# A change to a kernel

A Trainium2 kernel in raw Bass. Each change is traced through the code before it is run; then its result is given, and at the end why.

## The inputs

From the reference program:

~~~python
D_MODEL = 1024
BATCH = 1
SEQ = 1024
DEPTH = 1
DEC_BATCH = 1
DEC_SEQ = 32
PAST_LEN = 1024
CHUNK = 64
SSM_WIDTH = D_MODEL // 2
SSM_GROUP_CH = 16
SSM_GROUPS = SSM_WIDTH // SSM_GROUP_CH
SSM_STATE = 64
POOL_WIDTH = D_MODEL // 2
POOL_WINDOWS = (2, 4, 8, 16)
POOL_GROUPS = len(POOL_WINDOWS)
POOL_GROUP_CH = POOL_WIDTH // POOL_GROUPS
POOL_OUT_CH = D_MODEL // POOL_GROUPS
POOL_HIST = max(POOL_WINDOWS) - 1
IN_WIDTH = SSM_WIDTH + POOL_WIDTH + 2 * D_MODEL
D_FF = -(-8 * D_MODEL // (3 * 256)) * 256
RMS_EPS = 1e-6
A_RE_MAX = -1e-4
kernel_name = "s5_pool_gated_hybrid_stream_step"
~~~

The reference program's inputs, by name, type and shape:

~~~text
x_prompt: float32 [1, 1024, 1024]
x_sample: float32 [1, 32, 1024]
state_ssm_re: float32 [1, 1, 32, 64]
state_ssm_im: float32 [1, 1, 32, 64]
state_pool: float32 [1, 1, 15, 512]
g_mix: float32 [1, 1024]
w_in: float32 [1, 1024, 3072]
ssm_a_re: float32 [1, 32, 64]
ssm_a_im: float32 [1, 32, 64]
ssm_log_dt: float32 [1, 32]
ssm_b_re: float32 [1, 32, 64, 16]
ssm_b_im: float32 [1, 32, 64, 16]
ssm_c_re: float32 [1, 32, 16, 64]
ssm_c_im: float32 [1, 32, 16, 64]
ssm_d: float32 [1, 32, 16]
w_glu_a: float32 [1, 512, 1024]
w_glu_b: float32 [1, 512, 1024]
pool_w: float32 [1, 4, 128, 256]
pool_scale: float32 [1, 1024]
w_out: float32 [1, 1024, 1024]
g_ffn: float32 [1, 1024]
w_ffn_gate: float32 [1, 1024, 2816]
w_ffn_up: float32 [1, 1024, 2816]
w_ffn_down: float32 [1, 2816, 1024]
g_final: float32 [1024]
~~~

## The kernel

This version passes the check below. Parts that the changes do not touch are left out, as marked.

~~~python
from contextlib import ExitStack
import numpy as np
import concourse.bass as bass
from concourse import mybir
from concourse.alu_op_type import AluOpType as ALU
F32 = mybir.dt.float32
F32R = mybir.dt.float32r
I32 = mybir.dt.int32
ACT = mybir.ActivationFunctionType
ds = bass.ds
P = 128
D = 1024
SEQ, DEC = 1024, 32
T = SEQ + DEC
KD = D // P
# ... lines 16 to 18 left out
KS = W_SSM // P
G, H, NS = 32, 16, 64
PAIRS = G // 2
L = 8
NC = T // L
NCP = SEQ // L
NCG = NC + 1
SLOTS = NCG + 1
SEG, STEPS = 8, NCP // 8
WINDOWS = (2, 4, 8, 16)
HIST = 15
# ... lines 30 to 32 left out
XT_SLOTS = 4
SLAB = 8 * P
# ... lines 35 to 44 left out
S_FFN, T_FFN = 36, 48
S_DOWN, T_DOWN = 40, 52
T_LAST = T_DOWN + 8
HALF = T // 2
HB = HALF // 2
KH = KD // 2
PIECE = KH * P
N_LOOP = (FCH - 3) // 2
B11, T1, T2, B21, T3, B22, T4 = range(7)
MADE = (B11, T1, T3, T2, B21, B22, T4)
LOWS = (B11, T1, T2, B21, T3, B22, T4)
S_COPY, P5_COPY, U2_COPY, U3_COPY = 1, 2, 3, 4
C11, C22, C12, C21 = 1, 2, 3, 4
ORDER = (B11, T1, T2, B21, T3, B22, T4)
OUT_PAIRS = KD // 2
CHUNKS = ((0, 384), (384, 384), (768, 288))
def hybrid_layer(nc, t_in, t_out):
    ctx = ExitStack()
    with ctx:
        def sb(name, shape, dt=F32, stack=ctx):
            return stack.enter_context(nc.sbuf_tensor(name, shape, dt))
        def overlay(*tensors):
            with ExitStack() as stack:
                return [sb(n, s, d, stack) for n, s, d in tensors]
        def sem(name):
            return ctx.enter_context(nc.semaphore(name))
# ... lines 71 to 74 left out
        stage = sb("stage", [P, 2, SLAB])
        w_hi = sb("w_hi", [P, 2, SLAB], F32R)
        w_lo = sb("w_lo", [P, 2, SLAB], F32R)
# ... lines 78 to 91 left out
        U, S, TO, CA, W, UT, pl_hi, pl_lo, gate_t = overlay(
# ... lines 93 to 100 left out
        (xs,) = overlay(("xs", [P, KD, T], F32))
        _, WT = overlay(("pad1", [P, G * NCG], F32), ("WT", [P, 2, PAIRS, P], F32))
        q_space = G * NCG + 2 * PAIRS * SLOTS
        _, tmp_a, _, tmp_b = overlay(("pad2", [P, q_space], F32), ("tmp_a", [P, PAIRS * 9 * H], F32),
                                     ("pad3", [P, G * P - PAIRS * 9 * H + 2 * PAIRS * 9 * H], F32),
                                     ("tmp_b", [P, PAIRS * 9 * H], F32))
        ut_at = q_space + G * P + 2 * PAIRS * 9 * H + 2 * PAIRS * P
        w_at = q_space + G * P + 2 * PAIRS * 9 * H
        _, x_t = overlay(("pad17", [P, w_at], F32), ("x_t", [P, XT_SLOTS, D], F32))
        diag, rstd_u = overlay(("diag", [P, TT, P], F32), ("rstd_u", [P, L, NCG], F32))
        _, gate0 = overlay(("pad24", [P, q_space + PAIRS * 9 * H], F32), ("gate0", [P, T], F32))
        _, gate1 = overlay(("pad25", [P, w_at + PAIRS * 9 * H], F32), ("gate1", [P, T], F32))
        _, gate_s = overlay(("pad26", [P, ut_at], F32), ("gate_s", [P, 2, T], F32))
        _, UP, sum_a, sum_b = overlay(("pad5", [P, ut_at], F32), ("UP", [P, T + 2 * HIST], F32),
                                      ("sum_a", [P, T + 2 * HIST], F32), ("sum_b", [P, T + 2 * HIST], F32))
        pl_at = ut_at + KS * L * NCG
        _, b_raw, prm, CT, BD = overlay(
            ("pad6", [P, pl_at], F32), ("b_raw", [P, 2, PAIRS, H], F32), ("prm", [P, 3, PAIRS], F32),
            ("CT", [P, 2, PAIRS, H], F32), ("BD", [P, 2, PAIRS, 2 * H], F32))
        _, BB, PW, pt, skip_k, K_sb = overlay(
            ("pad18", [P, pl_at + 2 * T], F32), ("BB", [P, 2, PAIRS, H], F32), ("PW", [P, 2, L + 1, PAIRS], F32),
            ("pt", [P, 30, PAIRS], F32), ("skip_k", [2 * H, PAIRS * H], F32), ("K_sb", [2 * H, PAIRS, P], F32))
        _, CA_st = overlay(("pad7", [P, w_at], F32), ("CA_st", [P, G, P], F32))
        _, S_st = overlay(("pad19", [P, w_at - 2 * PAIRS * 9 * H], F32), ("S_st", [P, G, NCG], F32))
        n_fill = 6 * (SEG - 1) * (STEPS - 1)
        _, sc_a, sc_b = overlay(("pad20", [P, pl_at + 4 * T], F32), ("sc_a", [P, n_fill], F32), ("sc_b", [P, n_fill], F32))
        y_hi, y_lo = overlay(("y_hi", [P, KS, T], F32R), ("y_lo", [P, KS, T], F32R))
        _, YT = overlay(("pad9", [P, q_space], F32), ("YT", [P, KS, L, NCG], F32))
        _, ge_a, ge_b, ge_c = overlay(("pad10", [P, q_space + KS * L * NCG], F32), ("ge_a", [P, 2, L * NCG], F32),
                                      ("ge_b", [P, 2, L * NCG], F32), ("ge_c", [P, 2, T], F32))
# ... lines 131 to 137 stand in the diff
                  for name, dt in (("m_last", F32R), ("m_last_raw", F32))]
        _, out_sq, out_sum = overlay(("pad33", [P, q_space + 2 * KD * T + 2 * KH * HALF], F32), ("out_sq", [P, T], F32),
                                     ("out_sum", [P, PIECE], F32))
        hT, _, hg, = overlay(
            ("hT", [P, KD, T], F32), ("pad14", [P, q_space - KD * T], F32), ("hg", [P, KD, 2, T], F32R))
        hg_hi, hg_lo = hg[:, :, 0, :], hg[:, :, 1, :]
        _, sq, sq_sum = overlay(("pad34", [P, q_space + 2 * KD * T], F32), ("sq", [P, 2, T], F32), ("sq_sum", [P, T], F32))
        lo_at = 7 * T
        tail_at = q_space + 2 * KD * T
        tail_at = 2 * KD * T + q_space + 2 * KD * T
        sq_five = sq[:, :, :].rearrange("p a t -> p (a t)")[:, 0:5 * 384].rearrange("p (j c) -> p j c", j=5)
        base.close()
        f_hi, f_lo, f_g, f_s, f_u = overlay(
            ("f_hi", [P, 2, T], F32R), ("f_lo", [P, 2, T], F32R), ("f_g", [P, T], F32), ("f_s", [P, T], F32),
            ("f_u", [P, T], F32))
        f_h = f_u
        m_rest = [overlay((name, [P, 2, 4, KH, HALF], dt))[0] for name, dt in (("m_rest", F32R), ("m_rest_raw", F32))]
        _, gs, part = overlay(("pad15", [P, 4 * T], F32), ("gs", [P, 2, T], F32), ("part", [P, 2, HALF], F32))
        _, raw_a = overlay(("pad22", [P, lo_at], F32), ("raw_a", [P, 18, HALF], F32))
        _, low_a = overlay(("pad27", [P, lo_at], F32), ("low_a", [P, 18, HALF], F32R))
        _, raw_b, sum1 = overlay(("pad28", [P, tail_at], F32), ("raw_b", [P, 10, HALF], F32), ("sum1", [P, PIECE], F32))
        _, low_b = overlay(("pad29", [P, tail_at], F32), ("low_b", [P, 10, HALF], F32R))
        hg_at = 2 * KD * T + q_space
        _, op_hi, pair_y = overlay(("pad30", [P, hg_at], F32), ("op_hi", [P, 28, HALF], F32R), ("pair_y", [P, 2, SLAB], F32))
        _, f2_hi, f2_lo, w2_hi, _, w2_lo = overlay(
            ("pad31", [P, hg_at], F32), ("f2_hi", [P, 2, T], F32R), ("f2_lo", [P, 2, T], F32R),
            ("w2_hi", [P, 2, SLAB], F32R), ("pad32", [P, 2 * T - 2 * SLAB], F32), ("w2_lo", [P, 2, SLAB], F32R))
        (diag2,) = overlay(("diag2", [P, TT, P], F32))
        _, diag3 = overlay(("pad23", [P, 4 * T], F32), ("diag3", [P, 3, P], F32))
# ... lines 167 to 199 left out
            ap, k0 = [h for h in halves(low_a, low_b, j) if h[1] <= k][-1]
            return op_hi[:, 4 * j + k, :], ap[:, k - k0, :]
        def raw_tile(j, k):
            ap, k0 = [h for h in halves(raw_a, raw_b, j) if h[1] <= k][-1]
            return ap[:, k - k0, :]
        def m_piece(j, k):
            if j in (B11, T1):
                return [b[:, (B11, T1).index(j), :, k, :] for b in m_early]
            if j == T4:
                return [b[:, :, k, :] for b in m_last]
            return [b[:, :, (B21, B22, T2, T3).index(j), k, :] for b in m_rest]
        def m_high(j, k):
            return m_piece(j, k)[0][:, 0, :]
        def m_low(j, k):
            return m_piece(j, k)[0][:, 1, :]
        def m_raw(j, k):
# ... lines 216 to 222 stand in the diff
            return ap.rearrange("p (b t) -> p b t", b=2)
        sum2 = a8pow[:, :, :, :].rearrange("p a s q -> p (a s q)")
        pair_x = stage
        pairs_at = (pair_x, pair_y)
        w_hi4 = w_hi[:, :, :].rearrange("p s (h c) -> p (s h) c", h=2)
        w_lo4 = w_lo[:, :, :].rearrange("p s (h c) -> p (s h) c", h=2)
        part_s, part_u = part[:, 0, :], part[:, 1, :]
        part_5, part_g = rstd_row[:, 0:HALF], rstd_row[:, HALF:T]
        def raw_piece(st, m, h):
            return pairs_at[st][:, m, h * PIECE:(h + 1) * PIECE]
        def product_raw(st, i):
            return (raw_piece(st, 0, 0), sum1[:, :], sum2, raw_piece(st, 0, 1), raw_piece(st, 0, 0), raw_piece(st, 0, 1),
                    raw_piece(st, 1, 1))[i]
        def out_part(p, m, h):
            return (pair_z if p == 1 else pair_x)[:, m, h * PIECE:(h + 1) * PIECE]
        def out_raw(p, i):
            a11, a12, a22 = out_part(p, 0, 0), out_part(p, 0, 1), out_part(p, 1, 1)
            return (a11, out_sum[:, :], sum2, a12, a11, a12, a22)[i]
        def out_early(i):
            return early[:, i // 2, i % 2 * HALF:(i % 2 + 1) * HALF]
# ... lines 243 to 278 left out
        pooled_ready, pooled_hi, pooled_lo = sem("pooled_ready"), sem("pooled_hi"), sem("pooled_lo")
        gate_out, gate_in = [sem("gate_out0"), sem("gate_out1")], [sem("gate_in0"), sem("gate_in1")]
        gp_sig, mp_out = sem("gp_sig"), [sem("mp_out0"), sem("mp_out1")]
        s_stacked, ca_stacked = sem("s_stacked"), sem("ca_stacked")
        v_half, v_turn, v_evac, s_ready, y_turn, y_evac, st_evac = (
            sem("v_half"), sem("v_turn"), sem("v_evac"), sem("s_ready"), sem("y_turn"), sem("y_evac"), sem("st_evac"))
        y_out_dram, yt_in = sem("y_out_dram"), [sem(f"yt_in{n}") for n in range(KS)]
        y_sq, y_arg, y_sig, y_val, y_hi_ready, y_lo_ready = (
            sem("y_sq"), sem("y_arg"), sem("y_sig"), sem("y_val"), sem("y_hi_ready"), sem("y_lo_ready"))
        gs_sig, b_sig, mp_in, merged_ready, m_hi_ready, m_lo_ready = (
            sem("gs_sig"), sem("b_sig"), [sem("mp_in0"), sem("mp_in1")], sem("merged_ready"),
            sem("m_hi_ready"), sem("m_lo_ready"))
        ss_turned, hg_hi_ready, hg_lo_ready, sq_ready, sq_used = (
            sem("ss_turned"), sem("hg_hi_ready"), sem("hg_lo_ready"), sem("sq_ready"), sem("sq_used"))
        fs_ready, fh_ready, f_hi_ready, f_lo_ready = (
            sem("fs_ready"), sem("fh_ready"), sem("f_hi_ready"), sem("f_lo_ready"))
# ... lines 295 to 301 stand in the diff
        pair_in, sums_ready = [sem("pair_in0"), sem("pair_in1")], sem("sums_ready")
        piece_hi, piece_lo = sem("piece_hi"), sem("piece_lo")
        prod_done, copied, c_taken, down_added = sem("prod_done"), sem("copied"), sem("c_taken"), sem("down_added")
        sig_ready, sig_used, q_ready, q_hi, q_lo = (
            sem("sig_ready"), sem("sig_used"), sem("q_ready"), sem("q_hi"), sem("q_lo"))
        y_scaled, y_stored = sem("y_scaled"), sem("y_stored")
        small_out = sem("small_out")
        xt_in = [sem(f"xt_in{k}") for k in range(KD)]
        w_in = t_in["w_in"][0].rearrange("(k p) n -> p k n", p=P)
        w_a = t_in["w_glu_a"][0].rearrange("(k p) n -> p k n", p=P)
        w_b = t_in["w_glu_b"][0].rearrange("(k p) n -> p k n", p=P)
        w_o = t_in["w_out"][0].rearrange("(k p) n -> p k n", p=P)
        w_g = t_in["w_ffn_gate"][0].rearrange("(k p) n -> p k n", p=P)
        w_u = t_in["w_ffn_up"][0].rearrange("(k p) n -> p k n", p=P)
        w_d = t_in["w_ffn_down"][0].rearrange("(k p) n -> p k n", p=P)
        pool_w = t_in["pool_w"][0]
# ... lines 318 to 334 left out
        def _(sp):
            def slab(s, slot, pieces):
                if not (isinstance(s, int) and s < 2):
                    sp.wait_ge(lo_ready, s - 1)
                for i, (dst, src) in enumerate(pieces):
# ... lines 340 to 454 left out
            def load_out(p):
                for m in range(2):
                    if p == 0:
                        sp.wait_ge(lo_ready, S_GLU + KD)
                    elif p == 1:
                        sp.wait_ge(evac_done, T_GLU + 15)
                    elif p == 2:
                        sp.wait_ge(out_lo, 6 + m)
                    else:
                        sp.wait_ge(out_lo, 20 + m)
                    dst = pair_z if p == 1 else pair_x
# ... lines 466 to 478 left out
            for f in range(2):
                if f == 0:
                    sp.wait_ge(out_lo, 7 * OUT_PAIRS - 1)
                slab(S_FFN + 2 * f, 0, [(slab3(0), w_g[:, :, f * P:(f + 1) * P])])
                if f == 0:
                    sp.wait_ge(out_lo, 7 * OUT_PAIRS)
# ... lines 485 to 496 left out
            sp.wait_ge(tile_done, T_FFN + 4)
# ... lines 498 to 528 left out
        def _(pe):
            def tile(t, banks, slot, terms, hi, lo, ready=None, between=None):
                if not (isinstance(t, int) and t < 2):
                    pe.wait_ge(evac_done, t - 1)
                for i, (col, k) in enumerate(terms):
                    if ready is not None:
                        pe.wait_ge(ready, k + 1)
                    for step, (w, x) in enumerate(((w_hi, hi), (w_hi, lo), (w_lo, hi))):
# ... lines 537 to 611 left out
            def turn_v():
                pe.wait_ge(u_in, 16 * L)
                pe.wait_ge(w_evac, 8)
                for r in range(ROUNDS):
# ... lines 616 to 619 left out
                    for i, pr in enumerate(round_pairs(r)):
# ... lines 621 to 623 left out
            def turn_y():
# ... lines 625 to 629 left out
                for r in range(12):
# ... lines 631 to 633 left out
                    for i, pr in enumerate(prs):
# ... lines 635 to 676 left out
                    out = aux[:, tt // 4, (tt % 4) * P:(tt % 4 + 1) * P] if tt < 8 else bank_a[:, 2, 384:384 + DEC]
                    mm = pe.matmul(out, ones[0:tok(tt), :], diag2[0:tok(tt), tt, 0:tok(tt)], start=True, stop=True)
                if i == 2:
                    mm.then_inc(row_ready, 1)
            def out_product(p, i, q):
                j, slot, out = ORDER[i], (7 * p + i) % 4, couple(q)
                pe.wait_ge(out_lo, 7 * p + i + 1)
                for k in range(KH):
                    if p == 0:
                        pe.wait_ge(m_lo_ready, m_count(j, k))
                    for step, (w, x) in enumerate(((w_hi4, m_high), (w_hi4, m_low), (w_lo4, m_high))):
                        for b in range(2):
                            mm = pe.matmul(out[:, b, :], w[:, slot, k * P:(k + 1) * P], x(j, k)[:, b * HB:(b + 1) * HB],
                                           start=(i in (0, 1, 3) and k == 0 and step == 0), stop=(k == KH - 1 and step == 2),
                                           skip_group_check=True)
                mm.then_inc(out_done, 1)
# ... lines 693 to 724 stand in the diff
            def tile_by_blocks():
                pe.wait_ge(lo_ready, S_FFN + 4)
                pe.wait_ge(evac_done, T_FFN + 2)
                for b in range(3):
                    for k in range(KD):
                        for step, (w, x) in enumerate(((w_hi, hg_hi), (w_hi, hg_lo), (w_lo, hg_hi))):
                            mm = pe.matmul(bank_b[:, b, 0:BLK], w[:, 1, k * P:(k + 1) * P], x[:, k, b * BLK:(b + 1) * BLK],
                                           start=(k == 0 and step == 0), stop=(k == KD - 1 and step == 2))
                    mm.then_inc(up_block if b < 2 else tile_done, 1)
            tile_by_blocks()
            def down_first(n, r):
                if n % 4 == 0 and r == 0:
                    pe.wait_ge(lo_ready, S_DOWN + 1 + n // 4)
                if r == 0:
                    pe.wait_ge(evac_done, T_DOWN + n - 1)
                col = (4 * r + n % 4) * P
                for step, (w, x) in enumerate(((w_hi, f_hi), (w_hi, f_lo), (w_lo, f_hi))):
# ... lines 742 to 747 left out
            def product(j, slot, q, first, fresh=False):
                out = couple(q)
                if fresh:
                    pe.wait_ge(op_hi_ready, MADE.index(j) + 1)
                    for step, (w, is_low) in enumerate(((w_hi4, 0), (w_lo4, 0), (w_hi4, 1))):
                        if is_low:
                            pe.wait_ge(op_lo_ready, LOWS.index(j) + 1)
                        for k in range(KH):
                            x = op_tile(j, k)[is_low]
                            for b in range(2):
                                mm = pe.matmul(out[:, b, :], w[:, slot, k * P:(k + 1) * P], x[:, b * HB:(b + 1) * HB],
                                               start=(first and k == 0 and step == 0), stop=(k == KH - 1 and step == 2),
# ... lines 760 to 762 left out
                for k in range(KH):
                    hi, lo = op_tile(j, k)
                    for step, (w, x) in enumerate(((w_hi4, hi), (w_hi4, lo), (w_lo4, hi))):
                        for b in range(2):
                            mm = pe.matmul(out[:, b, :], w[:, slot, k * P:(k + 1) * P], x[:, b * HB:(b + 1) * HB],
                                           start=(first and k == 0 and step == 0), stop=(k == KH - 1 and step == 2),
                                           skip_group_check=True)
                mm.then_inc(prod_done, 1)
            def pair(p, f, s0, banks, free, fresh=False):
                qa, qb, qc = banks
                for i, j in enumerate((B11, T1, T2, B21, T3, B22, T4)):
# ... lines 774 to 783 left out
            def down(p, f, s0, d, n):
                if n == 0:
                    pe.wait_ge(c_taken, 4 * p + C11)
                elif n == 1:
# ... lines 788 to 792 left out
                for r in range(2):
                    slot = (s0 + 2 * (n // 4) + r) % 4
                    for step, (w, x) in enumerate(((w_hi4, f_hi), (w_hi4, f_lo), (w_lo4, f_hi))):
# ... lines 796 to 822 left out
            def last_down(i, f):
# ... lines 824 to 826 left out
                for r in range(2):
                    col = r * 4 * P + (n % 4) * P
                    for step, (w, x) in enumerate(((wh, hi), (wh, lo), (wl, hi))):
# ... lines 830 to 878 left out
        def _(act):
            def split(s, slot, landed, done, cols=SLAB, to=w_hi, freed=None):
                act.wait_ge(stage_in[slot], landed)
                if freed is not None:
                    act.wait_ge(out_done, freed)
                if done is not None:
                    act.wait_ge(tile_done, done)
                act.activation(to[:, slot, 0:cols], stage[:, slot, 0:cols], ACT.Copy).then_inc(hi_ready, 1)
            def landed(s):
                return 16 * (s // 2 + 1) + (64 if s >= S_OUT else 16 * ((s - S_GLU) // 2 + 1) if s >= S_GLU else 0)
            def half(s, h):
                act.wait_ge((second_in if h else stage_in)[s], 16)
                cols = slice(h * SLAB // 2, (h + 1) * SLAB // 2)
                act.activation(w_hi[:, s, cols], stage[:, s, cols], ACT.Copy).then_inc(hi_ready if h else first_half, 1)
            def take_hi(k):
                act.wait_ge(xs_in[k], 16)
                act.activation(x_hi[:, k, :], xs[:, k, :], ACT.Copy, scale=gains[:, 0, k:k + 1]).then_inc(x_hi_ready, 1)
# ... lines 896 to 899 left out
            def raw_u(n):
                act.wait_ge(tile_done, n + 1)
                banks = bank_b if n % 2 else bank_a
                for b0, nb, c0, nch, to in ((0, 2, 0, 44, 0), (2, 1, 88, 40, 88), (2, 1, 128, 4, NCP + 1)):
# ... lines 904 to 906 left out
                    ins = act.activation(o, i0, ACT.Copy)
                ins.then_inc(evac_done, 1)
            act.wait_ge(ones_ready, 1)
            act.activation(head[:, :], zeros[:, :], ACT.Copy)
# ... lines 911 to 937 left out
            root(1)
            split(5, 1, landed(5), 4)
            act.wait_ge(row_ready, 1)
            raw_u(3)
            def gate(n):
                act.wait_ge(evac_done, T_GATE + n + 1)
                act.activation(gate_at(n), gate_at(n), ACT.Sigmoid).then_inc(gs_sig, 1)
            def split_gate(n):
                split(S_GATE + n, n % 2, landed(S_GATE + n), T_GATE + n - 1)
            split_gate(2)
            gate(0)
            split_gate(3)
            gate(1)
            split_gate(4)
            for q in range(4):
                act.wait_ge(k_turn, q + 1)
# ... lines 954 to 960 stand in the diff
                    comp, q = r // 4, r % 4
                    act.activation(W[:, 4 * q:4 * q + 4, :, comp * NS:(comp + 1) * NS],
                                   aux[:, r % 2, :].rearrange("p (i g c) -> p i g c", i=4, g=2), ACT.Copy).then_inc(w_evac, 1)
            def sigmoid_p(g, r):
                act.wait_ge(evac_done, 5 * g + T_POOL + 2 + r)
# ... lines 966 to 978 stand in the diff
                split(S_POOL + n - (KD - 2), n % 2, landed(S_POOL + n - (KD - 2)), T_POOL + n - (KD - 1))
                gate(n)
            def stack_states():
                for comp in range(2):
                    act.wait_ge(s_ready, comp + 1)
                    for g2 in range(2):
                        act.activation(S_st[64 * comp:64 * comp + 64, g2:G:2, :], S[64 * g2:64 * g2 + 64, comp, :, 0:NCG],
                                       ACT.Copy).then_inc(s_stacked, 1)
                act.activation(out_state.rearrange("p s c q -> p c q s"), S[:, :, :, NCP:NCG + 1:NCG - NCP],
                               ACT.Copy).then_inc(st_evac, 1)
            def take_y():
                for r in range(12):
                    g2, n = r % 2, min(3, PAIRS - 3 * (r // 2))
                    act.wait_ge(y_turn, r + 1)
                    act.activation(U[:, 6 * (r // 2) + g2:6 * (r // 2) + 2 * n:2, :],
                                   aux[:, g2, 0:n * NCG].rearrange("p (i c) -> p i c", i=n), ACT.Copy).then_inc(y_evac, 1)
            def gelu(pair):
                for n in pair:
                    act.wait_ge(yt_in[n], 16)
                    if n >= 2:
                        act.wait_ge(y_val, n - 1)
                    act.activation(ge_a[:, n % 2, :], YT[:, n].rearrange("p j c -> p (j c)"), ACT.Square,
                                   scale=GELU_S).then_inc(y_sq, 1)
                for n in pair:
                    act.wait_ge(y_arg, n + 1)
                    act.activation(ge_b[:, n % 2, :], ge_a[:, n % 2, :], ACT.Sigmoid, scale=GELU_C).then_inc(y_sig, 1)
# ... lines 1005 to 1010 stand in the diff
                if p == 1:
                    act.wait_ge(out_z_in, 32)
                elif i in (0, 3):
                    act.wait_ge(out_in[0], 16 * (p if p else 1))
                elif i == 6:
                    act.wait_ge(out_in[1], 16 * (p if p else 1))
                if i in OUT_SUMS:
                    act.wait_ge(out_sums, 4 * p + OUT_SUMS[i])
                if c < 4:
                    act.wait_ge(tile_done, T_GLU + (14 if c < 2 else 16))
                else:
                    act.wait_ge(out_done, c - 3)
                act.activation(w_hi4[:, c % 4, :], out_raw(p, i), ACT.Copy).then_inc(out_hi, 1)
            def high_piece(j, k, sums=None):
                if sums is not None:
                    act.wait_ge(m_sum_ready, sums)
                act.activation(m_high(j, k), t1_raw[:, k, :] if j == T1 else m_raw(j, k), ACT.Copy).then_inc(m_hi_ready, 1)
            def glu(n, r, count):
                act.wait_ge(tile_done, n * 2 + (T_GLU + 2))
                act.activation(b3(glu_b[:, :]), B3, ACT.Sigmoid).then_inc(b_sig, 1)
                if n < KD - 2:
                    split(n + (S_GLU + 2), r, count, None)
# ... lines 1033 to 1038 stand in the diff
                    high_piece(B11, k)
                    high_piece(T1, k, n + 1)
                else:
                    high_piece(B21, k)
                    high_piece(T2, k, base + 1)
                    high_piece(T4, k, base + 2)
                    high_piece(T3, k, base + 3)
                    high_piece(B22, k)
            for g in range(4):
                s0, t0 = 4 * g + S_POOL, 5 * g + T_POOL
                split(s0 + 2, 0, landed(s0 + 2), t0 + 1)
                if g == 1:
                    stack_states()
                act.wait_ge(pooled_ready, g + 1)
                act.activation(pl_hi[:, :], (sum_b if g % 2 == 0 else sum_a)[:, 0:T], ACT.Copy).then_inc(pooled_hi, 1)
                act.dma_start(t_out["pool"][:, 0, g, :], UP[:, SEQ:SEQ + HIST]).then_inc(pool_out, 16)
                act.dma_start(t_out["pool"][:, 1, g, :], UP[:, T + HIST:T + 2 * HIST]).then_inc(pool_out, 16)
                split(s0 + 3, 1, landed(s0 + 3), t0 + 2, cols=2 * P)
                sigmoid_p(g, 0)
                if g == 2:
                    gelu((0, 1))
                split(s0 + 4, 0, landed(s0 + 4), t0 + 3)
                sigmoid_p(g, 1)
                split(s0 + 5, 1, landed(s0 + 5), t0 + 5)
                if g == 1:
                    take_y()
                if g == 2:
                    gelu((2, 3))
            for n in range(KD):
                glu(n, n % 2, 32 * (n // 2) + (landed(S_GLU) + 32))
            def square_tile(n):
                if n >= 2:
# ... lines 1071 to 1083 stand in the diff
                for i in range(4):
                    out_high(p, i)
                normal_tile(2 * p - 2)
                out_high(p, 4)
                normal_tile(2 * p - 1)
                for i in (5, 6):
                    out_high(p, i)
            split(S_FFN, 0, landed(S_FFN), None, freed=7 * OUT_PAIRS - 2)
            normal_tile(KD - 2)
            split(S_FFN + 1, 1, landed(S_FFN + 1), None, freed=7 * OUT_PAIRS)
            normal_tile(KD - 1)
            def sig_f(t_gate):
                act.wait_ge(evac_done, t_gate + 1)
                act.activation(f_s[:, :], f_g[:, :], ACT.Sigmoid).then_inc(fs_ready, 1)
            def hi_f(r, count, to=f_hi):
                act.wait_ge(fh_ready, count)
# ... lines 1100 to 1109 stand in the diff
                act.wait_ge(fh_block, b + 1)
                act.activation(f_hi[:, 1, cols], f_h[:, cols], ACT.Copy).then_inc(f_hi_block, 1)
            split(S_DOWN + 1, 1, landed(S_DOWN + 1), T_FFN + 4)
            def op_high(j):
                if j in (B11, B21, B22):
                    act.wait_ge(norm_ready, {B11: KD // 2, B21: KD, B22: KD}[j])
                else:
                    act.wait_ge(*{T1: (t1_ready, 1), T2: (t2_ready, 2), T3: (t3_ready, 1), T4: (t4_ready, 2)}[j])
                for raw, k in halves(raw_a, raw_b, j):
                    ins = act.activation(op_hi[:, 4 * j + k:4 * j + k + raw.shape[1], :], raw, ACT.Copy)
                ins.then_inc(op_hi_ready, 1)
            def high(st, i, slot, done, sums=None, arrived=None):
                if arrived is not None:
                    act.wait_ge(pair_in[st], arrived)
                if sums is not None:
                    act.wait_ge(sums_ready, sums)
                act.wait_ge(*done)
                act.activation(w_hi4[:, slot % 4, :], product_raw(st, i), ACT.Copy).then_inc(piece_hi, 1)
# ... lines 1128 to 1130 left out
            def down_high(st, j, slot, done, arrived=None):
# ... lines 1132 to 1134 left out
                act.activation(w_hi4[:, slot % 4, :], raw_piece(st, j // 2, j % 2), ACT.Copy).then_inc(piece_hi, 1)
            def keep(to, q, done):
                act.wait_ge(prod_done, done)
                act.activation(b2(to), couple(q), ACT.Copy).then_inc(copied, 1)
# ... lines 1139 to 1142 left out
            def hi_q(q, c, p, to=f_hi):
# ... lines 1144 to 1147 left out
                act.activation(at_quarter(to, q), at_quarter(gs, q), ACT.Copy).then_inc(q_hi, 1)
# ... lines 1149 to 1161 left out
            act.wait_ge(tile_done, T_FFN + 4)
            for j in (B11, T1, T3, T2):
# ... lines 1164 to 1231 left out
            def last_high(j):
# ... lines 1233 to 1235 left out
                act.activation(to[:, r, :], pairs_at[st][:, r, :], ACT.Copy).then_inc(piece_hi, 1)
# ... lines 1237 to 1241 left out
            for i in range(3 * KD):
# ... lines 1243 to 1248 left out
                elif n and 5 * b + n > 3:
# ... lines 1250 to 1255 left out
        def _(pool):
            def lo(s, slot, cols=SLAB, hi=w_hi, to=w_lo):
# ... lines 1258 to 1265 left out
            for s in range(8, S_GLU):
                lo(s, s % 2, 2 * P if s >= S_POOL and s % 4 == 3 else SLAB)
# ... lines 1268 to 1270 left out
            def out_low(p, i):
                c = 7 * p + i
                pool.wait_ge(out_hi, c + 1)
                pool.tensor_tensor(w_lo4[:, c % 4, :], out_raw(p, i), w_hi4[:, c % 4, :], ALU.subtract).then_inc(out_lo, 1)
            def out_pieces(p):
# ... lines 1276 to 1292 left out
                pool.wait_ge(out_lo, 7 * p + 1)
# ... lines 1294 to 1296 left out
                pool.wait_ge(out_lo, 7 * p + 4)
# ... lines 1298 to 1301 left out
                pool.wait_ge(out_lo, 7 * p + 7)
            for p in range(OUT_PAIRS):
# ... lines 1304 to 1313 left out
            t_sum(T4, B21, T2, t4_ready)
            def low(st, i, slot, count):
                pool.wait_ge(piece_hi, count)
# ... lines 1317 to 1356 left out
            for b, (c0, c) in enumerate(CHUNKS):
# ... lines 1358 to 1363 left out
        def _(dve):
# ... lines 1365 to 1490 left out
            def gate(n):
                dve.wait_ge(tile_done, T_GATE + n + 1)
                if n >= 2:
                    dve.wait_ge(gate_out[n % 2], 16 * (n // 2))
                tt_(b3(gate_at(n)), bank3(T_GATE + n), b3(rstd_row[:, :]), MUL).then_inc(evac_done, 1)
# ... lines 1496 to 1539 left out
            gate(0)
# ... lines 1541 to 1550 left out
            gate(1)
# ... lines 1552 to 1559 left out
            gate(2)
# ... lines 1561 to 1571 left out
            gate(3)
# ... lines 1573 to 1634 left out
            gate(4)
            scan_start()
            scan_steps(1, 5)
            gate(5)
            scan_steps(5, 9)
            gate(6)
            scan_steps(9, 13)
            gate(7)
# ... lines 1643 to 1680 left out
                    scan_fill(0, FILLS[:1])
                if g == 2:
                    gelu((0, 1))
                pool_gate(g, 1)
                for r in range(2):
                    pool_last(g, r)
                if g == 0:
                    scan_fill(0, FILLS[1:])
                    scan_fill(1, FILLS[:1])
                    take_up(1)
                    scan_fill(1, FILLS[1:])
                if g == 2:
                    gelu((2, 3))
            def merge(n, m, r):
                dve.wait_ge(tile_done, n * 2 + (T_GLU + 1))
                if not (isinstance(n, int) and n == 0):
# ... lines 1697 to 1704 stand in the diff
                dve.wait_ge(evac_done, n * 2 + (T_GLU + 2))
                dve.wait_ge(mp_in[r], m * 16 + 16)
                k, base = n % KH, KH + 3 * (n - KH)
                for h, j in enumerate((B11, T3) if n < KH else (B21, B22)):
                    cols = slice(h * HALF, (h + 1) * HALF)
                    ins = tt_(m_raw(j, k), glu_a[:, cols], pool_t[:, r, cols], ADD)
                ins.then_inc(merged_ready, 1)
                dve.wait_ge(merged_ready, n + 1)
                if n < KH:
                    tt_(t1_raw[:, k, :], m_raw(T3, k), m_raw(B11, k), SUB).then_inc(m_sum_ready, 1)
                    dve.wait_ge(m_sum_ready, n + 1)
                else:
                    tt_(m_raw(T2, k), m_raw(B22, k), t1_raw[:, k, :], SUB).then_inc(m_sum_ready, 1)
                    dve.wait_ge(m_sum_ready, base + 1)
                    tt_(m_raw(T4, k), m_raw(B21, k), m_raw(T2, k), SUB).then_inc(m_sum_ready, 1)
                    tt_(m_raw(T3, k), m_raw(B22, k), m_raw(T3, k), SUB).then_inc(m_sum_ready, 1)
                    dve.wait_ge(m_sum_ready, base + 3)
            def low_parts(n):
                for j in M_FIRST if n < KH else M_SECOND:
                    low_piece(j, n % KH)
            HIGHS = (B21, T2, T4, T3, B22)
            def low_piece(j, k):
                dve.wait_ge(m_hi_ready, 2 * k + M_FIRST.index(j) + 1 if j in M_FIRST else 2 * KH + 5 * k + HIGHS.index(j) + 1)
# ... lines 1728 to 1738 stand in the diff
                dve.scalar_tensor_tensor(hg_lo[:, n, :], hT[:, n, :], gains[:, 1, n:n + 1], hg_hi[:, n, :], MUL,
                                         SUB).then_inc(hg_lo_ready, 1)
            def add_squares(n):
                if n == 0:
                    return
                dve.wait_ge(sq_ready, n + 1)
# ... lines 1745 to 1758 stand in the diff
            dve.wait_ge(xt_in[1], 16)
            out_add(0, 4, C22, 3)
            add_early(1, C22)
            out_add(0, 5, C12, 0)
            add_early(2, C12)
            out_add(0, 6, C21, 3)
            for p in range(1, OUT_PAIRS):
# ... lines 1766 to 1772 stand in the diff
                add_squares(2 * p - 2)
                out_add(p, 2, C12, qb)
                low_tile(2 * p - 1)
                out_add(p, 3, C11, qa)
                add_squares(2 * p - 1)
# ... lines 1778 to 1784 stand in the diff
            dve.wait_ge(ss_turned, 1)
            inverse_root(2, aux[:, 0, 0:TT], diag2)
            take_rows(2, bank_a)
            def hidden_gate(r):
                dve.wait_ge(tile_done, T_FFN + 2 * r + 1)
                tt_(b3(f_g[:, :]), A3, b3(rstd_row[:, :]), MUL).then_inc(evac_done, 1)
            def hidden_silu(r):
                dve.wait_ge(evac_done, T_FFN + 2 * r + 1)
                dve.wait_ge(fs_ready, r + 1)
                then(tt_(f_g[:, :], f_g[:, :], f_s[:, :], MUL))
            def hidden_up(r):
                dve.wait_ge(tile_done, T_FFN + 2 * r + 2)
                tt_(b3(f_u[:, :]), B3, b3(rstd_row[:, :]), MUL).then_inc(evac_done, 1)
                dve.wait_ge(evac_done, T_FFN + 2 * r + 2)
                tt_(f_h[:, :], f_g[:, :], f_u[:, :], MUL).then_inc(fh_ready, 1)
            def hidden_lo(r):
                dve.wait_ge(f_hi_ready, r + 1)
                tt_(f_lo[:, r, :], f_h[:, :], f_hi[:, r, :], SUB).then_inc(f_lo_ready, 1)
            def norm(k):
                for h in range(2):
                    j = ((B11, T3), (B21, B22))[k // KH][h]
                    cols = slice(h * HALF, (h + 1) * HALF)
                    ins = dve.scalar_tensor_tensor(raw_tile(j, k % KH), hT[:, k, cols], gains[:, 1, k:k + 1], rstd_row[:, cols],
                                                   MUL, MUL)
                ins.then_inc(norm_ready, 1)
            def op_low(j, h):
                dve.wait_ge(op_hi_ready, MADE.index(j) + 1)
                if j in (B21, T2):
# ... lines 1813 to 1832 left out
            def take_c11(p, b, qa):
                dve.wait_ge(prod_done, b + 4)
                dve.wait_ge(copied, 4 * p + S_COPY)
                tt_(b2(at_quarter(gs, C11)), couple(qa), b2(part_s), ADD).then_inc(c_taken, 1)
            def gate_take(p, b, banks, c):
# ... lines 1838 to 1844 left out
                tt_(b2(at_quarter(gs, C12)), couple(qc), b2(part_u), ADD).then_inc(c_taken, 1)
                mul_q(C22, c)
                dve.wait_ge(prod_done, b + 7)
                dve.tensor_copy(b2(at_quarter(gs, C21)), couple(qb)).then_inc(c_taken, 1)
# ... lines 1849 to 1856 left out
            def up_take(p, b, banks, c, to=f_lo):
# ... lines 1858 to 1861 left out
                tt_(b2(part_s), couple(qa), b2(part_s), ADD).then_inc(c_taken, 1)
# ... lines 1863 to 1868 left out
                tt_(b2(part_u), couple(qc), b2(part_u), ADD).then_inc(c_taken, 1)
# ... lines 1870 to 1872 left out
                tt_(b2(at_quarter(gs, C21)), couple(qb), b2(at_quarter(gs, C21)), MUL).then_inc(c_taken, 1)
# ... lines 1874 to 1889 left out
            def scale_block(b):
# ... lines 1891 to 1895 left out
                else:
                    dve.wait_ge(tile_done, T_FFN + 4)
                    tt_(f_u[:, cols], bank_b[:, b, 0:BLK], rstd_row[:, cols], MUL).then_inc(evac_done, 1)
                    dve.wait_ge(evac_done, T_FFN + 4)
# ... lines 1900 to 1906 left out
            def t2_half(h):
                k = slice(2 * h, 2 * h + 2)
                tt_(whole(T2)[:, k], whole(B22)[:, k], whole(T1)[:, k], SUB).then_inc(t2_ready, 1)
# ... lines 1910 to 2001 left out
~~~

## The check

Each version is built for the chip and then run in the instruction-level simulator with its race detector on. The run must end, and the outputs must be finite and agree with the reference within bounds. A version can fail by a data race, a semaphore race, a deadlock, NaN or inf, wrong values, a read of memory that it has not written, or a refusal by the build. The simulator fills memory that was never written with NaN and refuses most reads of bytes that still belong to an earlier tile.

## Change 1, to the kernel above

~~~diff
--- before.py
+++ after.py
@@ -131,7 +131,7 @@
         _, glu_a, glu_b, pool_t, sig_s, t1_raw = overlay(
             ("pad11", [P, q_space], F32), ("glu_a", [P, T], F32), ("glu_b", [P, T], F32), ("pool_t", [P, 2, T], F32),
             ("sig_s", [P, 2, T], F32), ("t1_raw", [P, KH, HALF], F32))
-        _, early, pair_z = overlay(("pad35", [P, q_space], F32), ("early", [P, 4, T], F32), ("pair_z", [P, 2, SLAB], F32))
+        _, early, pair_z = overlay(("pad35", [P, q_space + 2 * T], F32), ("early", [P, 2, T], F32), ("pair_z", [P, 2, SLAB], F32))
         m_early = [overlay((f"{name}_pad", [P, q_space + KD * T], F32), (name, [P, 2, 2, KH, HALF], dt))[1]
                    for name, dt in (("m_early", F32R), ("m_early_raw", F32))]
         m_last = [overlay((f"{name}_pad", [P, q_space + 2 * KD * T], F32), (name, [P, 2, KH, HALF], dt))[1]
@@ -216,7 +216,13 @@
             return m_piece(j, k)[1][:, 1, :]
         M_FIRST, M_SECOND = (B11, T1), (T2, B21, T3, B22, T4)
         def m_count(j, k):
-            return 2 * k + M_FIRST.index(j) + 1 if j in M_FIRST else 2 * KH + 5 * k + M_SECOND.index(j) + 1
+            if j in M_FIRST:
+                return 2 * k + M_FIRST.index(j) + 1
+            if k < 2:
+                return 2 * KH + 5 * k + M_SECOND.index(j) + 1
+            return 2 * KH + 10 + 2 * M_SECOND.index(j) + k - 1
+        def taken(p, count):
+            return 7 * p + count - 3
         def couple(q):
             return psum[:, 2 * q:2 * q + 2, 0:HB]
         def b2(ap):
@@ -295,7 +301,7 @@
         norm_ready, t1_ready, t2_ready, t3_ready, t4_ready = (
             sem("norm_ready"), sem("t1_ready"), sem("t2_ready"), sem("t3_ready"), sem("t4_ready"))
         out_in, out_z_in, out_sums = [sem("out_in0"), sem("out_in1")], sem("out_z_in"), sem("out_sums")
-        out_hi, out_lo, out_added = sem("out_hi"), sem("out_lo"), sem("out_added")
+        out_hi, out_lo, out_added, out_kept = sem("out_hi"), sem("out_lo"), sem("out_added"), sem("out_kept")
         out_done, out_taken, m_sum_ready = sem("out_done"), sem("out_taken"), sem("m_sum_ready")
         up_block, up_scaled, fh_block, f_hi_block = sem("up_block"), sem("up_scaled"), sem("fh_block"), sem("f_hi_block")
         op_hi_ready, op_lo_ready = sem("op_hi_ready"), sem("op_lo_ready")
@@ -693,32 +699,38 @@
             def out_pair(p, banks):
                 qa, qb, qc = banks
                 if p >= 2:
-                    pe.wait_ge(out_taken, 7 * (p - 1))
+                    pe.wait_ge(out_taken, taken(p - 1, 0))
                 out_product(p, 0, qb)
                 if p:
-                    pe.wait_ge(out_taken, 7 * p - 3)
+                    pe.wait_ge(out_taken, taken(p - 1, 4))
                 else:
                     pe.wait_ge(evac_done, T_GLU + 15)
                 out_product(p, 1, qc)
-                pe.wait_ge(out_taken, 7 * p + 1)
+                if p:
+                    pe.wait_ge(out_taken, taken(p, 1))
+                else:
+                    pe.wait_ge(out_kept, 1)
                 out_product(p, 2, qb)
                 if p:
-                    pe.wait_ge(out_taken, 7 * p - 1)
+                    pe.wait_ge(out_taken, taken(p - 1, 6))
                 else:
                     pe.wait_ge(evac_done, T_GLU + 16)
                 out_product(p, 3, qa)
-                pe.wait_ge(out_taken, 7 * p + 3)
+                if p:
+                    pe.wait_ge(out_taken, taken(p, 3))
+                else:
+                    pe.wait_ge(out_kept, 3)
                 out_product(p, 4, qb)
                 out_product(p, 5, qc)
-                pe.wait_ge(out_taken, 7 * p + 5)
+                pe.wait_ge(out_taken, taken(p, 5))
                 out_product(p, 6, qb)
             for p in range(OUT_PAIRS):
                 out_pair(p, (0, 2, 1) if p % 2 else (1, 3, 0))
-            pe.wait_ge(out_taken, 7 * OUT_PAIRS - 1)
+            pe.wait_ge(out_taken, taken(OUT_PAIRS - 1, 6))
             pe.wait_ge(lo_ready, S_FFN + 1)
             tile(T_FFN, bank_a, 0, ALL, hg_hi, hg_lo, ready=hg_lo_ready, between=sum_squares)
             pe.wait_ge(lo_ready, S_FFN + 2)
-            pe.wait_ge(out_taken, 7 * OUT_PAIRS)
+            pe.wait_ge(out_taken, taken(OUT_PAIRS - 1, 7))
             tile(T_FFN + 1, bank_b, 1, ALL, hg_hi, hg_lo, between=spread_rows)
             pe.wait_ge(lo_ready, S_FFN + 3)
             tile(T_FFN + 2, bank_a, 0, ALL, hg_hi, hg_lo)
@@ -954,7 +966,6 @@
                 act.activation(K_sb[:, 4 * q:4 * q + 4, :], aux[0:2 * H, q % 2, :].rearrange("h (i c) -> h i c", i=4),
                                ACT.Copy).then_inc(k_evac, 1)
             gate(2)
-            split_gate(5)
             def take_w():
                 for r in range(8):
                     act.wait_ge(w_turn, r + 1)
@@ -966,13 +977,14 @@
                 act.activation(gate_t[:, r, :], gate_t[:, r, :], ACT.Sigmoid).then_inc(gp_sig, 1)
             act.wait_ge(gate_out[1], 16)
             take_w()
+            split_gate(5)
             gate(3)
-            split_gate(6)
-            gate(4)
             for r in range(ROUNDS):
                 act.wait_ge(v_turn, r + 1)
                 out, src = state_half(r, 0)
                 act.activation(out, src, ACT.Copy).then_inc(v_evac, 1)
+            split_gate(6)
+            gate(4)
             split_gate(7)
             gate(5)
             for n in (6, 7):
@@ -1005,6 +1017,9 @@
                 for n in pair:
                     act.wait_ge(y_val, n + 1)
                     act.activation(y_hi[:, n, :], ge_c[:, n % 2, :], ACT.Copy).then_inc(y_hi_ready, 1)
+            def keep_early(i, bank):
+                act.wait_ge(out_done, i + 1)
+                act.activation(b2(out_early(i)), couple(bank), ACT.Copy).then_inc(out_kept, 1)
             OUT_SUMS = {1: 1, 2: 2, 4: 3, 5: 4}
             def out_high(p, i):
                 c = 7 * p + i
@@ -1033,6 +1048,9 @@
                 else:
                     for i in (0, 1) if n == KD - 2 else (2, 3):
                         out_high(0, i)
+                if n == KD - 1:
+                    keep_early(0, 3)
+                    keep_early(1, 0)
                 act.wait_ge(merged_ready, n + 1)
                 k, base = n % KH, KH + 3 * (n - KH)
                 if n < KH:
@@ -1071,13 +1089,14 @@
                     act.wait_ge(sq_used, n - 1)
                 act.activation(rstd_row[:, :] if n else out_sq[:, :], hT[:, n, :], ACT.Square).then_inc(sq_ready, 1)
             def normal_tile(n):
-                act.wait_ge(out_taken, 7 * (n // 2) + (7 if n % 2 else 6))
+                act.wait_ge(out_taken, taken(n // 2, 7 if n % 2 else 6))
                 if n // 2 == 0:
                     act.wait_ge(out_added, 3)
                 if n // 2 == 2:
                     act.wait_ge(out_done, 7 * 3 + 1)
                 act.activation(hg_hi[:, n, :], hT[:, n, :], ACT.Copy, scale=gains[:, 1, n:n + 1]).then_inc(hg_hi_ready, 1)
                 square_tile(n)
+            keep_early(2, 3)
             for i in (4, 5, 6):
                 out_high(0, i)
             for p in range(1, OUT_PAIRS):
@@ -1100,10 +1119,10 @@
                 act.activation(to[:, r, :], f_h[:, :], ACT.Copy).then_inc(f_hi_ready, 1)
             root(2)
             split(S_FFN + 2, 0, landed(S_FFN + 2), T_FFN + 1)
+            sig_f(T_FFN)
             split(S_FFN + 3, 1, landed(S_FFN + 3), T_FFN + 2)
-            sig_f(T_FFN)
+            hi_f(0, 1)
             split(S_DOWN, 0, landed(S_DOWN), T_FFN + 3)
-            hi_f(0, 1)
             sig_f(T_FFN + 2)
             for b in range(3):
                 cols = slice(b * BLK, (b + 1) * BLK)
@@ -1697,8 +1716,10 @@
                     dve.wait_ge(merged_ready, n)
                 dve.wait_ge(gate_in[r], m * 16 + 16)
                 tt_(b3(glu_a[:, :]), A3, b3(sig_s[:, r, :]), MUL).then_inc(evac_done, 1)
-                if n:
+                if 0 < n < KD - 1:
                     low_parts(n - 1)
+                elif n:
+                    low_piece(T2, KH - 2)
                 dve.wait_ge(evac_done, n * 2 + (T_GLU + 1))
                 dve.wait_ge(b_sig, n + 1)
                 tt_(glu_a[:, :], glu_a[:, :], glu_b[:, :], MUL).then_inc(evac_done, 1)
@@ -1728,11 +1749,14 @@
                 tt_(m_low(j, k), t1_raw[:, k, :] if j == T1 else m_raw(j, k), m_high(j, k), SUB).then_inc(m_lo_ready, 1)
             for n in range(KD):
                 merge(n, n // 2, n % 2)
-            low_parts(KD - 1)
+            for j in M_SECOND:
+                for k in (KH - 2, KH - 1):
+                    if (j, k) != (T2, KH - 2):
+                        low_piece(j, k)
             def out_add(p, i, q, bank):
                 dve.wait_ge(out_done, 7 * p + i + 1)
-                if i in (3, 4, 5):
-                    dve.wait_ge(out_taken, 7 * p + i - 2)
+                if p and i in (3, 4, 5):
+                    dve.wait_ge(out_taken, taken(p, i - 2))
                 tt_(b2(out_quarter(p, q)), couple(bank), b2(out_quarter(p, q)), ADD).then_inc(out_taken, 1)
             def low_tile(n):
                 dve.wait_ge(hg_hi_ready, n + 1)
@@ -1745,14 +1769,10 @@
                 if n >= 2:
                     dve.wait_ge(sq_used, n - 1)
                 tt_(out_sq[:, :], out_sq[:, :], rstd_row[:, :], ADD).then_inc(sq_used, 1)
-            def keep_early(i, bank):
-                dve.wait_ge(out_done, i + 1)
-                dve.tensor_copy(b2(out_early(i)), couple(bank)).then_inc(out_taken, 1)
             def add_early(i, q):
-                dve.wait_ge(out_taken, i + 4)
+                dve.wait_ge(out_taken, taken(0, i + 4))
+                dve.wait_ge(out_kept, i + 1)
                 tt_(out_quarter(0, q), out_quarter(0, q), out_early(i), ADD).then_inc(out_added, 1)
-            for i, bank in enumerate((3, 0, 3)):
-                keep_early(i, bank)
             dve.wait_ge(xt_in[0], 16)
             out_add(0, 3, C11, 1)
             add_early(0, C11)
@@ -1766,7 +1786,7 @@
                 qa, qb, qc = (0, 2, 1) if p % 2 else (1, 3, 0)
                 dve.wait_ge(xt_in[2 * p], 16)
                 out_add(p, 0, C11, qb)
-                dve.wait_ge(out_taken, 7 * p)
+                dve.wait_ge(out_taken, taken(p, 0))
                 low_tile(2 * p - 2)
                 dve.wait_ge(xt_in[2 * p + 1], 16)
                 out_add(p, 1, C22, qc)
@@ -1778,7 +1798,7 @@
                 out_add(p, 4, C22, qb)
                 out_add(p, 5, C12, qc)
                 out_add(p, 6, C21, qb)
-            dve.wait_ge(out_taken, 7 * OUT_PAIRS)
+            dve.wait_ge(out_taken, taken(OUT_PAIRS - 1, 7))
             for n in (KD - 2, KD - 1):
                 low_tile(n)
                 add_squares(n)
~~~

### Trace

1. Diff, in order.
 - `early` shrinks to [P,2,T] at q_space+2T; `pair_z` stays at q_space+4T.
 - `m_count` gets a new numbering for k >= 2; `taken` is new.
 - Semaphore `out_kept` is new.
 - PE `out_pair` and the two later tile waits are renumbered.
 - ACT: `split_gate(5)` moves behind `take_w`; `split_gate(6)` and `gate(4)` move behind the v rounds.
 - ACT `keep_early` replaces the DVE one, reading couples 3, 0, 3.
 - ACT `sig_f(T_FFN)` and `hi_f(0,1)` each move one split earlier.
 - DVE `merge(7)` does only `low_piece(T2, 2)`; nine pieces follow the loop.
 - `out_add`, `add_early` and `normal_tile` waits are renumbered.

2. `early`: which bytes does it now cover? The glu overlay puts glu_a at q_space, glu_b at +T, pool_t at +2T..+4T and sig_s at +4T. So early 0 and 1 fill pool_t[:,0,:], and early 2 fills the first half of pool_t[:,1,:]. `out_early(2)` indexes `early[:, 1, 0:HALF]`, which is in bounds.

3. Can ACT overwrite pool_t while DVE reads it? `keep_early(0,3)` and `(1,0)` stand in `glu(7)` before its `merged_ready, 8` wait. ACT passed `merged_ready, 7` in `glu(6)`, so merge(6), the last reader of r=0, has ended; it had also waited for its mp_in DMA. Merge(7) uses r=1, which is disjoint. `keep_early(2,3)` comes after the loop, hence after `merged_ready` 8. The increment is on the second of two adds, and the Trainium skill gives VectorE a strict FIFO queue with each operation draining. Ordered.

4. What later overwrites `early`? hg starts at q_space with 2T per tile, so hg[1] is at +2T..+4T. `normal_tile(1)` has n//2 == 0 and waits `out_added, 3`, the last read of early 2. DVE's `low_tile(1)` follows `hg_hi_ready, 2`. hg[0] now lies on glu_a and glu_b only, whose last reads precede `merged_ready` 8, already passed by ACT.
 Other overlays: gate0 begins at 8544+4608 = 13152, above early's end 8544+4224 = 12768. YT (8544..12800) belongs to the gelu stage, before pool_t was filled.

5. `m_count` against the real increments. `low_parts(0..3)` gives 1..8, `low_parts(4)` 9..13, and `low_parts(5)`, issued in merge(6), 14..18. Merge(7) gives T2,k=2 as 19. After the loop: T2,3 is 20; B21,2 is 21; B21,3 is 22; T3 23, 24; B22 25, 26; T4 27, 28. The formula 18 + 2·index + k - 1 gives T2,2=19, B21,3=18+2+2=22 and T4,3=18+8+2=28. Equal.

6. Is the in-place low piece safe? m_low and m_raw share bytes. `low_piece(T2,2)` waits m_hi_ready 8+10+1+1 = 20; the high order B21, T2 gives 19, 20 in glu(6). T4's sum read m_raw(T2,2) earlier on DVE, and `m_sum_ready, base + 3` was waited for. T2,3 waits for 25, met in glu(7). The later pieces each wait for their own high count.

7. Out counting. Pair 0 increments out_taken only for i=3..6: 1, 2, 3, 4. `taken(0,4)`=1, `taken(0,5)`=2, `taken(0,6)`=3, `taken(0,7)`=4=`taken(1,0)`. For p=1: `taken(1,1)`=5, one after 4; `taken(1,5)`=9, after i=0..4; `taken(1,7)`=11. Last: `taken(3,7)`=25=4+21. PE's old 7p-3 is `taken(p-1,4)` and 7p-1 is `taken(p-1,6)`; p=1 gives 1 and 3, matching couple 1 taken at i=3 and couple 0 at i=5.
 out_add(0,3..5) drops a wait on the removed keeps; each first touches a distinct quarter. `add_early` waits for both the quarter and `out_kept`.

8. PSUM. Product 0 writes couple 3, product 1 couple 0, product 2 accumulates on couple 3. PE waits `out_kept, 1` before product 2 and `out_kept, 3` before products 4 and 5. ACT reads couple 3 after out_done 1, couple 0 after 2 and couple 3 after 3. Product 3 writes couple 1, other banks, after `evac_done, T_GLU + 16`. No shared bank is open to two engines. ACT may read PSUM and write fp32 SBUF; `b2` and `couple` both give [P,2,HB].

9. Does ACT blocking on out_done in glu(7) close a cycle? Product 0 needs out_lo 1 and m_lo at most 7. Product 1 needs evac T_GLU+15, merge(7)'s first operation, which waits for `merged_ready` 7, m_lo 8 and out_lo 2. The highs for c=0,1 were issued in glu(6), and `b_sig` 8 precedes the keeps. DVE's `low_piece(T2,2)` needs only glu(6). `keep_early(2)` needs product 2, hence m_lo 20, out_lo 3 and out_kept 1, all fed earlier. Pool's interleaving is partly left out, but its out_low increments rise in order and it does not wait on out_kept in any printed line. No cycle in what is printed.

10. Gate splits. `take_w` now precedes `split_gate(5)`. This hangs if PE issues tile T_GATE+5 before the w turns. Likewise, `split_gate(6)` after the v rounds hangs if tile T_GATE+6, or an SP slab load behind it, precedes turn_v or u_in. Those PE and SP lines are left out. The printed `gate(3)` waits for evac T_GATE+4, which needs tile T_GATE+3, fed by `split_gate(3)`. `gate(4)` and DVE's `gate(4)` need tile T_GATE+4, fed by `split_gate(4)`, still ahead of both moves. DVE places `scan_start` directly after `gate(4)` and before `gate(5)`, which fits a PE order with v turns ahead of the late gate tiles. No cycle is shown.

11. FFN reorder. `sig_f(T_FFN)` needs DVE's `hidden_gate(0)`: tile T_FFN and the rows spread inside tile T_FFN+1, fed by S_FFN+1, split already. `hi_f(0,1)` needs `hidden_up(0)`, after tile T_FFN+1. Does it overwrite diag2, which shares f_hi's base? spread_rows runs inside tile T_FFN+1 and matmuls complete in order, so tile_done T_FFN+2, waited for by `hidden_up(0)`, covers those reads. f_s is rewritten by `sig_f(T_FFN + 2)` still after `hi_f`, as needed.

12. Weighing. No printed line leads to a failure. The riskiest new access is ACT's write of early over pool_t, closed by `act.wait_ge(merged_ready, n + 1)` of glu(6) and glu(7). What remains is a deadlock through the unprinted order of gate tiles and turns. A pass is expected.

Verdict before the run: it passes the check (chance of passing: 77 in 100).

### Result

The version passed the check.

## Why change 1 passed

A near version failed with a data race:

~~~text
RaceCondition: Single-core race (core 0)
WRITE(early) without proper synchronization with prior op READ(glu_a) which is DVE instruction #478, but this WRITE is only synchronized with DVE instructions through #474.
Prior Instruction I-12820 : DVE TensorTensor wait:S[mp_in1]>=64 out=[dt.float32@m_rest_raw_set+10032:[[16896, 128], [1, 528]]] in=[dt.float32@glu_a_set:[[1056, 128], [1, 528]], dt.float32@pool_t_set+1056:[[2112, 128], [1, 528]]] op=AluOpType.add 
[cut]
~~~

From that version to this one:

~~~diff
--- before.py
+++ after.py
@@ -132,5 +132,5 @@
             ("pad11", [P, q_space], F32), ("glu_a", [P, T], F32), ("glu_b", [P, T], F32), ("pool_t", [P, 2, T], F32),
             ("sig_s", [P, 2, T], F32), ("t1_raw", [P, KH, HALF], F32))
-        _, early, pair_z = overlay(("pad35", [P, q_space], F32), ("early", [P, 4, T], F32), ("pair_z", [P, 2, SLAB], F32))
+        _, early, pair_z = overlay(("pad35", [P, q_space + 2 * T], F32), ("early", [P, 2, T], F32), ("pair_z", [P, 2, SLAB], F32))
         m_early = [overlay((f"{name}_pad", [P, q_space + KD * T], F32), (name, [P, 2, 2, KH, HALF], dt))[1]
                    for name, dt in (("m_early", F32R), ("m_early_raw", F32))]
~~~

The place most likely to break is ACT's new write of `early` while DVE may still be in `merge(7)`. `keep_early(0, 3)` and `keep_early(1, 0)` run in `glu(7)` before its own `merged_ready` wait, so ACT has waited only for `merged_ready` 7, from `merge(6)`. `out_early(0)` and `out_early(1)` fill row 0 of `early`.

With the pad at `q_space + 2 * T`, that row lies on `pool_t[:, 0, :]`. Its last reader is `merge(6)` (r = 0), covered by that wait; `merge(7)` reads r = 1. `keep_early(2, 3)` writes over `pool_t[:, 1, :]` only after the loop, behind `merged_ready` 8.

In the near version `early` began at `q_space`, so row 0 lay on `glu_a`. The message names a DVE add with `wait:S[mp_in1]>=64`, which is m = 3, r = 1, n = 7, reading `glu_a` and `pool_t_set+1056`. Its output offset 10032 = 8448 + 3 * 528 is B21, k = 3. ACT was synchronized only through DVE #474, and the read is #478. The changed overlay line is all that differs. The deciding rule is from the code and the message: each overlaid write by another engine than the reader's needs a wait covering the last reader of exactly those bytes.

On a chip. No chip run of this version is shown, and a pass in the simulator leaves that open.

The trace in hindsight. The forecast was right. Steps 2 and 3 decided it: step 2 placed rows 0 and 1 of `early` on the two `pool_t` halves, and step 3 matched them to `merged_ready` 7 and 8. One statement is false, in step 4: "gate0 begins at 8544+4608 = 13152". `PAIRS * 9 * H` is 16 * 9 * 16 = 2304, so `gate0` begins at 10848 and does overlap `early` (10656 to 12768). The gate stage precedes `pool_t`, which lies on the same bytes. The pass settles the doubts of steps 9 and 10, which rested partly on left-out Pool, PE and SP lines.

To carry over. When a save of early results moves to another engine and into overlaid scratch, map each destination row to the tensor beneath it and check that the waits already passed on the new engine cover that tensor's last reader.
